# A change to a kernel

A Trainium2 kernel in Tile for eight cores. Each change is traced through the code before it is run; then its result is given, and at the end why.

## The inputs

From the reference program:

~~~python
D_MODEL = 1024
BATCH = 1
SEQ = 512
DEPTH = 1
HEAD_DIM = 64
RWKV_WIDTH = D_MODEL // 2
MOBA_WIDTH = D_MODEL - RWKV_WIDTH
RWKV_HEADS = RWKV_WIDTH // HEAD_DIM
MOBA_HEADS = MOBA_WIDTH // HEAD_DIM
DECAY_RANK = 32
AAA_RANK = 32
GATE_RANK = 96
GN_EPS = 64e-5
L2_EPS = 1e-12
MOBA_BLOCK = 256
MOBA_TOPK = 3
Q_CHUNK = 128
N_GROUPS = 4
EXPERTS_PER_GROUP = 8
D_EXPERT = 256
EXPERT_TOPK = 2
LN_EPS = 1e-5
DEEPNORM_ALPHA = float((2 * DEPTH) ** 0.25)
DEEPNORM_BETA = float((8 * DEPTH) ** -0.25)
NEG_INF = -1e30
RWKV_SPLITS = (RWKV_WIDTH, RWKV_WIDTH, RWKV_WIDTH, DECAY_RANK, AAA_RANK, GATE_RANK)
MOBA_SPLITS = (MOBA_WIDTH, MOBA_WIDTH, MOBA_WIDTH)
RWKV_COLS = sum(RWKV_SPLITS)
IN_COLS = RWKV_COLS + sum(MOBA_SPLITS)
kernel_name = "rwkv7_moba_hier_moe_deepnorm"
_drawn_inputs = setup_float32
def setup_float32(seed: int = 0) -> dict:
    key = jax.random.key(0)
    ks = jax.random.split(key, 32)
    f32 = jnp.float32
    D = D_MODEL
    nrm = lambda k, shape, s: jax.random.normal(k, shape, f32) * s
    return {
        "x": nrm(ks[0], (BATCH, SEQ, D), 1.0),
        "w_in": nrm(ks[1], (D, IN_COLS), D ** -0.5),
        "mu_shift": jax.random.uniform(ks[2], (RWKV_COLS,), f32),
        "w0": nrm(ks[3], (RWKV_WIDTH,), 0.5),
        "w_lora_up": nrm(ks[4], (DECAY_RANK, RWKV_WIDTH), 0.1 * DECAY_RANK ** -0.5),
        "a0": nrm(ks[5], (RWKV_WIDTH,), 0.1),
        "a_lora_up": nrm(ks[6], (AAA_RANK, RWKV_WIDTH), 0.1 * AAA_RANK ** -0.5),
        "g_lora_up": nrm(ks[7], (GATE_RANK, RWKV_WIDTH), GATE_RANK ** -0.5),
        "k_k": 0.85 + nrm(ks[8], (RWKV_WIDTH,), 0.05),
        "k_a": 1.0 + nrm(ks[9], (RWKV_WIDTH,), 0.05),
        "r_k": nrm(ks[10], (RWKV_HEADS, HEAD_DIM), 0.1),
        "gn_w": 1.0 + nrm(ks[11], (RWKV_WIDTH,), 0.01),
        "gn_b": nrm(ks[12], (RWKV_WIDTH,), 0.01),
        "w_out": nrm(ks[13], (D, D), DEEPNORM_BETA * D ** -0.5),
        "ln1_g": 1.0 + nrm(ks[14], (D,), 0.01),
        "ln1_b": nrm(ks[15], (D,), 0.01),
        "w_group": nrm(ks[16], (D, N_GROUPS), D ** -0.5),
        "b_group": nrm(ks[17], (N_GROUPS,), 0.01),
        "w_expert": nrm(ks[18], (D, N_GROUPS * EXPERTS_PER_GROUP), D ** -0.5),
        "b_expert": nrm(ks[19], (N_GROUPS * EXPERTS_PER_GROUP,), 0.01),
        "w1_exp": nrm(ks[20], (N_GROUPS, EXPERTS_PER_GROUP, D, D_EXPERT), D ** -0.5),
        "w3_exp": nrm(ks[21], (N_GROUPS, EXPERTS_PER_GROUP, D, D_EXPERT), D ** -0.5),
        "w2_exp": nrm(ks[22], (N_GROUPS, EXPERTS_PER_GROUP, D_EXPERT, D), DEEPNORM_BETA * D_EXPERT ** -0.5),
        "ln2_g": 1.0 + nrm(ks[23], (D,), 0.01),
        "ln2_b": nrm(ks[24], (D,), 0.01),
    }
def setup_float32(seed=0):
    import zlib
    import numpy as np
    out = dict(_drawn_inputs(seed))
    spreads = {}
    factors = {'w_lora_up': 8.0,
     'a0': 3.434,
     'a_lora_up': 4.569,
     'k_k': 8.0,
     'k_a': 3.345,
     'gn_w': 8.0,
     'gn_b': 8.0,
     'ln1_g': 3.723,
     'ln1_b': 3.895,
     'b_group': 8.0,
     'b_expert': 6.824,
     'ln2_g': 5.815,
     'ln2_b': 5.697}
    for name, (base, spread) in spreads.items():
        noise = np.random.default_rng([zlib.crc32(name.encode()), seed]).standard_normal(out[name].shape)
        drawn = base * np.exp(spread * noise) if base else spread * noise
        out[name] = __import__('jax').numpy.asarray(drawn.astype(out[name].dtype))
    for name, factor in factors.items():
        out[name] = (out[name] * factor).astype(out[name].dtype)
    return out
def setup_inputs():
    return {k: jnp.asarray(v).astype(jnp.bfloat16) for k, v in setup_float32(0).items()}
~~~

## The kernel

This version passes the check below.

~~~python
import contextlib
import math
import ml_dtypes
import numpy as np
import concourse.bass as bass
import concourse.tile as tile
from concourse import mybir
F32 = mybir.dt.float32
BF = mybir.dt.bfloat16
ACT = mybir.ActivationFunctionType
ALU = mybir.AluOpType
AX = mybir.AxisListType
GROUPS = [list(range(8))]
ALPHA = float(2 ** 0.25)
CDEC = 0.5 * math.exp(-0.5)
CAP = 64
def input_shard_spec():
    ax = ("core_a", "core_b", "hbm")
    return {
        "w0": (ax,), "a0": (ax,), "k_k": (ax,), "k_a": (ax,),
        "gn_w": (ax,), "gn_b": (ax,), "r_k": (ax, None),
        "w_lora_up": (None, ax), "a_lora_up": (None, ax), "g_lora_up": (None, ax),
        "w1_exp": (("core_a", "core_b"), "hbm", None, None),
        "w3_exp": (("core_a", "core_b"), "hbm", None, None),
        "w2_exp": (("core_a", "core_b"), "hbm", None, None),
    }
def _consts():
    p = np.arange(128)
    q64 = p % 64
    c64 = np.arange(64)
    e = {}
    e["id"] = np.eye(128)
    e["id2"] = q64[:, None] == c64[None]
    e["ones"] = np.ones((128, 64))
    f = {}
    f["j1"] = 0.5 * (q64[:, None] == q64[None])
    f["pa"] = ALPHA * np.eye(128)
    b = {}
    b["mle"] = q64[:, None] <= c64[None]
    b["mlt"] = q64[:, None] < c64[None]
    b["mL"] = q64[:, None] > c64[None]
    rs = np.ones((128, 4, 64))
    rs[:, :, 0] = 0
    b["rst"] = rs.reshape(128, 256)
    b["cm"] = np.where(p[None] > p[:, None], -1e30, 0.0)
    b["su"] = p[:, None] < p[None]
    b["on"] = np.ones((128, 128))
    d = np.zeros((128, 2, 32))
    for h in range(2):
        d[:, h, h * 16:(h + 1) * 16] = (p % 16)[:, None] == np.arange(16)[None]
    b["dl"] = d.reshape(128, 64)
    al, ad = ALPHA, np.zeros((128, 3, 128))
    for m in range(3):
        w = float(np.float32(al).astype(ml_dtypes.bfloat16))
        ad[:, m] = w * np.eye(128)
        al -= w
    b["ad"] = ad.reshape(128, 384)
    t = np.arange(512)
    hi, lo = (t // 16) * 16, t % 16
    ka = np.zeros((8, 4, 512))
    for h in range(8):
        sl = 2.0 ** (-(h + 1))
        ka[h] = np.stack([sl * hi, sl * lo, sl * np.ones(512), sl * np.ones(512)])
    qa = np.stack([np.ones(512), np.ones(512), -hi, -lo])
    def pack(d, dt):
        off, arrs, o = {}, [], 0
        for k, v in d.items():
            v = np.asarray(v, np.float32)
            off[k] = (o, v.shape[1])
            o += v.shape[1]
            arrs.append(v)
        return np.concatenate(arrs, 1).astype(dt), off
    fa, fo = pack(f, np.float32)
    ea, eo = pack(e, np.float32)
    ba, bo = pack(b, ml_dtypes.bfloat16)
    return fa, fo, ea, eo, ba, bo, ka.astype(ml_dtypes.bfloat16), qa.astype(ml_dtypes.bfloat16)
def kernel(tc: tile.TileContext, ins: dict, outs: list) -> None:
    nc = tc.nc
    x = ins["x"][0]
    w_in = ins["w_in"]
    out = outs[0][0]
    fa, fo, ea, eo, ba, bo, ka, qa = _consts()
    idd = nc.inline_tensor(np.eye(128).astype(ml_dtypes.bfloat16), name="id_tab")
    io = np.broadcast_to(np.arange(1, CAP + 1)[None, :, None], (128, CAP, 16)).reshape(128, CAP * 16)
    iod = nc.inline_tensor(io.astype(ml_dtypes.bfloat16), name="io_tab")
    ced = nc.inline_tensor(ea, name="ce_tab")
    cfd = nc.inline_tensor(fa, name="cf_tab")
    cbd = nc.inline_tensor(ba, name="cb_tab")
    kad = nc.inline_tensor(ka, name="ka_tab")
    qad = nc.inline_tensor(qa, name="qa_tab")
    mm = nc.tensor.matmul
    V, S, G = nc.vector, nc.scalar, nc.gpsimd
    with tc.sbuf_pool(name="sp", bufs=1) as sp, contextlib.ExitStack() as es:
        ph1 = tc.sbuf_pool(name="sb1", bufs=1)
        sb = ph1.__enter__()
        pools = [tc.psum_pool(name="psa", bufs=3), tc.psum_pool(name="psb", bufs=2), tc.psum_pool(name="pse", bufs=2), tc.psum_pool(name="psc", bufs=1)]
        pa_, pb_, pe_, pc_ = [p.__enter__() for p in pools]
        def mkps(pool, nm):
            return lambda shape=(128, 512), dt=F32: pool.tile(list(shape), dt, name=nm, tag=nm)
        ps, psf, psq, pst = mkps(pa_, "ps"), mkps(pb_, "pf"), mkps(pe_, "pq"), mkps(pc_, "pt")
        pid = nc.sync.partition_id()
        XS = sb.tile([128, 4, 1024], BF, name="XS")
        IDB = sp.tile([128, 128], BF, name="IDB")
        CB = sp.tile([128, ba.shape[1]], BF, name="CB")
        IO = sp.tile([128, CAP * 16], BF, name="IO")
        CE = sp.tile([128, ea.shape[1]], F32, name="CE")
        CF = sp.tile([128, fa.shape[1]], F32, name="CF")
        W = sb.tile([128, 8, 544], BF, name="W")
        cb = lambda k: CB[:, bo[k][0]:bo[k][0] + bo[k][1]]
        cf = lambda k: CF[:, fo[k][0]:fo[k][0] + fo[k][1]]
        ce = lambda k: CE[:, eo[k][0]:eo[k][0] + eo[k][1]]
        idb = IDB[:]
        wv = w_in.rearrange("(k p) c -> p k c", p=128)
        xv = x.rearrange("(i p) c -> p i c", p=128)
        mu = ins["mu_shift"]
        PV = sb.tile([32, 128], BF, name="PV")
        J_WA, J_R, J_K, J_V, J_W0, J_A0, J_KK, J_KA, _ = range(9)
        V.memset(PV[:], 0.0)
        wu = sb.tile([128, 512], BF, name="wu")
        V.memset(wu[:], 0.0)
        wa = sb.tile([1, 8], F32, name="wa")
        V.memset(wa[:], 0.0)
        WLb = sb.tile([64, 64], BF, name="WLb")
        PV2 = sb.tile([32, 128], BF, name="PV2")
        V.memset(PV2[:], 0.0)
        nc.sync.dma_start(out=XS[:, 0:2, :], in_=xv[:, 0:2, :])
        nc.sync.dma_start(out=IDB[:], in_=idd[:, :])
        nc.sync.dma_start(out=XS[:, 2:4, :], in_=xv[:, 2:4, :])
        S.dma_start(out=PV[6:7, 0:64], in_=ins["k_k"][:].unsqueeze(0))
        S.dma_start(out=PV[7:8, 0:64], in_=ins["k_a"][:].unsqueeze(0))
        S.activation(wa[:], wa[:], ACT.Exp)
        S.dma_start(out=W[:, :, 0:64], in_=wv[:, :, 1536:1600])
        WL = sb.tile([128, 64], F32, name="WL")
        WG = sb.tile([96, 64], F32, name="WG")
        Ka = sb.tile([68, 512], BF, name="Ka")
        Qa = sb.tile([68, 512], BF, name="Qa")
        GNW = sb.tile([128, 64], F32, name="GNW")
        GNB = sb.tile([128, 64], F32, name="GNB")
        XO = sp.tile([128, 512], BF, name="XO")
        WO = sp.tile([128, 8, 1024], BF, name="WO")
        LNB = sp.tile([128, 4, 512], BF, name="LNB")
        LG = sp.tile([16, 128], BF, name="LG")
        GBT = sp.tile([128, 16], F32, name="GBT")
        WR = sp.tile([128, 8, 36], F32, name="WR")
        BR = sp.tile([1, 36], F32, name="BR")
        W1 = [sp.tile([128, 8, 256], BF, name=f"W1_{e}") for e in range(4)]
        W3 = [sp.tile([128, 8, 256], BF, name=f"W3_{e}") for e in range(4)]
        W2 = [sp.tile([128, 2, 1024], BF, name=f"W2_{e}") for e in range(4)]
        def small_loads():
            G.dma_start(out=PV[0:1, 0:64], in_=mu[1536:1600].unsqueeze(0))
            for r, nme in ((4, "w0"), (5, "a0")):
                G.dma_start(out=PV[r:r + 1, 0:64], in_=ins[nme][:].unsqueeze(0))
            G.dma_start(out=WLb[0:32, :], in_=ins["w_lora_up"][:, :])
            G.dma_start(out=WLb[32:64, :], in_=ins["a_lora_up"][:, :])
            G.dma_start(out=PV2[0:1, 0:64], in_=ins["r_k"][:, :])
            G.dma_start(out=PV2[1:2, 0:96], in_=mu[1600:1696].unsqueeze(0))
            G.dma_start(out=WG[:], in_=ins["g_lora_up"][:, :])
            G.dma_start(out=GNW[:], in_=ins["gn_w"][:].partition_broadcast(128))
            G.dma_start(out=GNB[:], in_=ins["gn_b"][:].partition_broadcast(128))
        def router_loads():
            G.dma_start(out=WR[:, :, 0:4], in_=ins["w_group"].rearrange("(k p) c -> p k c", p=128))
            G.dma_start(out=WR[:, :, 4:36], in_=ins["w_expert"].rearrange("(k p) c -> p k c", p=128))
            G.dma_start(out=BR[:, 0:4], in_=ins["b_group"][:].unsqueeze(0))
            G.dma_start(out=BR[:, 4:36], in_=ins["b_expert"][:].unsqueeze(0))
        nc.sync.dma_start(out=PV[1:4, 0:64], in_=mu[0:1536].rearrange("(a b) -> a b", a=3)[:, bass.ds(pid * 64, 64)])
        nc.sync.dma_start(out=W[:, :, 160:224], in_=wv[:, :, bass.ds(pid * 64 + 512, 64)])
        nc.sync.dma_start(out=W[:, :, 224:288], in_=wv[:, :, bass.ds(pid * 64, 64)])
        nc.sync.dma_start(out=W[:, :, 288:352], in_=wv[:, :, bass.ds(pid * 64 + 1024, 64)])
        nc.sync.dma_start(out=CE[:], in_=ced[:, :])
        nc.sync.dma_start(out=CB[:], in_=cbd[:, :])
        for j in range(3):
            nc.sync.dma_start(out=W[:, :, 352 + j * 64:416 + j * 64], in_=wv[:, :, bass.ds(pid * 64 + 1696 + 512 * j, 64)])
        nc.sync.dma_start(out=W[:, :, 64:160], in_=wv[:, :, 1600:1696])
        for j, nme in enumerate(("ln1_g", "ln1_b")):
            nc.sync.dma_start(out=LG[j * 8:(j + 1) * 8, :], in_=ins[nme].rearrange("(k p) -> k p", p=128))
        nc.sync.dma_start(out=Qa[64:68, :], in_=qad[:, :])
        nc.sync.dma_start(out=Ka[64:68, :], in_=kad[bass.ds(pid, 1), :, :].rearrange("o r c -> (o r) c"))
        for h in range(2):
            nc.sync.dma_start(out=XO[h * 64:(h + 1) * 64, :], in_=x[bass.ds(pid * 64, 64), h * 512:(h + 1) * 512])
        nc.sync.dma_start(out=CF[:], in_=cfd[:, :])
        nc.sync.dma_start(out=IO[:], in_=iod[:, :])
        wov = ins["w_out"].rearrange("(b r p) n -> b p r n", b=2, p=64)
        for b in range(2):
            nc.sync.dma_start(out=WO[b * 64:(b + 1) * 64, :, :], in_=wov[b])
        for j, nme in enumerate(("ln1_g", "ln1_b", "ln2_g", "ln2_b")):
            for h in range(2):
                nc.sync.dma_start(out=LNB[h * 64:(h + 1) * 64, j, :], in_=ins[nme][h * 512:(h + 1) * 512].partition_broadcast(64))
        for e in range(4):
            nc.sync.dma_start(out=W1[e][:], in_=ins["w1_exp"][0, e].rearrange("(k p) f -> p k f", p=128))
            nc.sync.dma_start(out=W3[e][:], in_=ins["w3_exp"][0, e].rearrange("(k p) f -> p k f", p=128))
        def late_loads():
            for e in range(4):
                nc.sync.dma_start(out=W2[e][:], in_=ins["w2_exp"][0, e].rearrange("(k p) d -> p k d", p=128))
        Yr = sp.tile([128, 8, 2, 64], BF, name="Yr")
        HG = [sp.tile([128, 8, 256], BF, name=f"HG{j}") for j in range(2)]
        GR = sp.tile([128, 4, 4], F32, name="GR")
        PR = [sp.tile([128, 4, 2, 256], BF, name=f"PR{j}") for j in range(2)]
        OG = [sp.tile([128, 8, 256], BF, name=f"OG{j}") for j in range(2)]
        Yrf = Yr[:].rearrange("p s b c -> p s (b c)")
        PRf = [t[:].rearrange("p i h c -> p (i h c)") for t in PR]
        cc = es.enter_context(tc.collective(
            replica_groups=GROUPS, sems=8,
            shared_outs=[Yrf, HG[0][:], HG[1][:], GR[:], PRf[0], PRf[1], OG[0][:], OG[1][:]]))
        def send(k, dst, src, **kw):
            inc = cc.remote_dma_broadcast_einops(dst, src, remote_sem=cc.sems[k], **kw)
            cc.wait_inc(cc.sems[k], inc, acquire=[dst])
        halves = [slice(0, 64), slice(64, 128)]
        HP = [(i, a) for i in range(4) for a in range(2)]
        ENG = mybir.EngineType
        ms1 = tc.manual_schedule(engines={ENG.PE, ENG.Activation, ENG.DVE, ENG.Pool})
        ms1.__enter__()
        xT = sb.tile([128, 8, 576], BF, name="xT")
        DP = sb.tile([128, 4, 65], F32, name="DP")
        mh = sp.tile([128, 4], F32, name="mh")
        V.memset(xT[:, :, 0:1], 0.0)
        V.memset(DP[:, :, 0:1], 1.0)
        V.memset(mh[:], -0.5)
        pw = ps()
        for _ in range(9):
            mm(pw[:], wu[:, 0:128], wu[:], start=True, stop=True)
        small_loads()
        for i in range(4):
            tp = (ps if i < 3 else psq)((128, 8, 128), BF)
            for k in range(8):
                nc.tensor.transpose(tp[:, k, :], XS[:, i, k * 128:(k + 1) * 128], idb)
            V.tensor_copy(xT[:, 0:5, 1 + i * 128:129 + i * 128], tp[:, 0:5, :])
            S.copy(xT[:, 5:8, 1 + i * 128:129 + i * 128], tp[:, 5:8, :])
        def par_proj(c0):
            t = ps((128, 4, 65))
            for k in range(8):
                for a in range(2):
                    rhs = xT[:, k, a * 64:a * 64 + 512].rearrange("p (i c) -> p i c", c=128)[:, :, 0:65]
                    mm(t[a * 64:(a + 1) * 64, :, :], W[:, k, c0:c0 + 64], rhs, start=(k == 0), stop=(k == 7))
            return t
        def mix_a(p, j, name):
            t = sb.tile([128, 4, 64], F32, name=name)
            S.activation(t[:], p[:, :, 1:65], ACT.Identity, scale=col(OM, j))
            return t
        def mix_b(t, p, j):
            V.scalar_tensor_tensor(t[:], p[:, :, 0:64], col(PT, j), t[:], op0=ALU.mult, op1=ALU.add)
        col = lambda t, j, n=128: t[0:n, j:j + 1]
        PT = sb.tile([128, 32], F32, name="PT")
        OM = sb.tile([128, 32], F32, name="OM")
        PH = sb.tile([128, 32], F32, name="PH")
        OH = sb.tile([128, 32], F32, name="OH")
        V.tensor_copy(PV[0:8, 64:128], PV[0:8, 0:64])
        pt = psf((128, 32), BF)
        nc.tensor.transpose(pt[:], PV[:], idb[0:32, 0:32])
        V.tensor_copy(PT[:], pt[:])
        V.tensor_scalar(OM[:], PT[:], -1.0, 1.0, op0=ALU.mult, op1=ALU.add)
        V.tensor_scalar(PH[:], PT[:], 0.5, None, op0=ALU.mult)
        V.tensor_scalar(OH[:], PT[:], -0.5, 1.0, op0=ALU.mult, op1=ALU.add)
        for a in range(2):
            V.tensor_copy(WL[halves[a], :], WLb[:])
        pA = par_proj(0)
        pk = par_proj(160)
        LA = mix_a(pA, J_WA, "LA")
        mix_b(LA, pA, J_WA)
        LT = sb.tile([128, 4, 64], F32, name="LT")
        S.activation(LT[:], LA[:], ACT.Tanh)
        pr = par_proj(224)
        kx = mix_a(pk, J_K, "kx")
        mix_b(kx, pk, J_K)
        za = [psf((128, 4, 64)), psf((128, 4, 64))]
        for q in range(2):
            for a in range(2):
                qs = slice(a * 64 + q * 32, a * 64 + q * 32 + 32)
                mm(za[q][halves[a], :, :], WL[qs, :], (LT, LA)[q][qs, :, :], start=True, stop=True,
                   tile_position=(a * 64 + q * 32, a * 64))
        pv = par_proj(288)
        tz = sb.tile([128, 256], F32, name="tz")
        ta = sb.tile([128, 4, 64], F32, name="ta")
        S.activation(tz[:], za[0][:], ACT.Tanh, bias=col(PH, J_W0), scale=0.5)
        V.tensor_scalar(tz[:], tz[:], 1.0, None, op0=ALU.add)
        sq = sb.tile([128, 4, 64], F32, name="sq")
        S.activation(sq[:], kx[:], ACT.Square, scale=col(PT, J_KK))
        S.activation(ta[:], za[1][:], ACT.Tanh, bias=col(PH, J_A0), scale=0.5)
        Lc = sb.tile([128, 256], F32, name="Lc")
        V.tensor_tensor_scan(Lc[:], cb("rst"), tz[:], 0.0, op0=ALU.mult, op1=ALU.add)
        na = sb.tile([128, 4, 64], F32, name="na")
        kt = sb.tile([128, 4, 64], F32, name="kt")
        bb = sb.tile([128, 4, 64], F32, name="bb")
        KP = sb.tile([128, 4, 64], F32, name="KP")
        G.tensor_scalar(na[:], ta[:], -0.5, -0.5, op0=ALU.mult, op1=ALU.add)
        G.tensor_tensor(bb[:], kx[:], na[:], op=ALU.mult)
        G.tensor_scalar(kt[:], ta[:], col(PH, J_KA), col(OH, J_KA), op0=ALU.mult, op1=ALU.add)
        G.tensor_tensor(KP[:], kx[:], kt[:], op=ALU.mult)
        GD = sb.tile([96, 512], F32, name="GD")
        GA = sb.tile([128, 4, 64], F32, name="GA")
        GB = sb.tile([128, 4, 64], F32, name="GB")
        rk = sb.tile([128, 4, 64], F32, name="rk")
        bs = sb.tile([128, 4], F32, name="bs")
        PT2 = sb.tile([128, 2], F32, name="PT2")
        OM2 = sb.tile([128, 1], F32, name="OM2")
        Yh = sp.tile([128, 8, 2, 64], BF, name="Yh")
        Vm = sb.tile([128, 4, 64], BF, name="Vm")
        VV = sb.tile([128, 4, 64], F32, name="VV")
        t_ = {}
        def qk_mm(h):
            if h == 0:
                t_["c"] = psq()
            for k in (2 * h, 2 * h + 1):
                mm(t_["c"][:], W[:, k, 352:480], xT[:, k, 1:513], start=(k == 0), stop=(k == 7))
        def qk_ev():
            S.activation(Qa[0:64, :], t_["c"][0:64, :], ACT.Copy, scale=0.125)
            S.copy(Ka[0:64, :], t_["c"][64:128, :])
        def vm_mm(h):
            if h == 0:
                t_["vm"] = psq((128, 4, 64))
            for i in (h,):
                for k in range(8):
                    mm(t_["vm"][:, i, :], xT[:, k, 1 + i * 128:129 + i * 128], W[:, k, 480:544], start=(k == 0), stop=(k == 7))
        def vm_ev():
            S.copy(Vm[:], t_["vm"][:])
        def gd_mm(h):
            if h == 0:
                t_["gd"] = pst()
            for k in (2 * h, 2 * h + 1):
                mm(t_["gd"][0:96, :], W[:, k, 64:160], xT[:, k, 1:513], start=(k == 0), stop=(k == 7))
        def par2():
            V.tensor_copy(PV2[0:1, 64:128], PV2[0:1, 0:64])
            p = psf((128, 32), BF)
            nc.tensor.transpose(p[:], PV2[:], idb[0:32, 0:32])
            V.tensor_copy(PT2[:], p[:, 0:2])
            V.tensor_scalar(OM2[:], PT2[:, 1:2], -1.0, 1.0, op0=ALU.mult, op1=ALU.add)
        def par3():
            p = psf((128, 16), BF)
            nc.tensor.transpose(p[:], LG[:], idb[0:16, 0:16])
            V.tensor_copy(GBT[:], p[:])
        def gd_a():
            S.activation(GD[:], t_["gd"][0:96, :], ACT.Identity, scale=OM2[0:96, :])
        def gd_b():
            V.scalar_tensor_tensor(GD[:, 1:512], t_["gd"][0:96, 0:511], PT2[0:96, 1:2], GD[:, 1:512], op0=ALU.mult, op1=ALU.add)
        def gd_c():
            S.activation(GD[:], GD[:], ACT.Tanh, scale=0.5)
            G.tensor_scalar(GD[:], GD[:], 0.5, 0.5, op0=ALU.mult, op1=ALU.add)
        def score(i):
            n = (i + 1) * 128
            sc = t_["sc", i] = psq()
            mm(sc[:, 0:n], Qa[:, i * 128:(i + 1) * 128], Ka[:, 0:n], start=True, stop=False)
            mm(sc[:, i * 128:n], idb, cb("cm"), start=False, stop=True)
        def rmax(i):
            n = (i + 1) * 128
            mx = t_["mx", i] = sb.tile([128, 1], F32, name=f"mx{i}")
            V.reduce_max(mx[:], t_["sc", i][:, 0:n], axis=AX.X)
            V.tensor_scalar(mx[:], mx[:], -1.0, None, op0=ALU.mult)
        def expo(i):
            n = (i + 1) * 128
            Pp = t_["P", i] = sb.tile([128, 512], BF, name=f"Pp{i}")
            sm = t_["sm", i] = sb.tile([128, 1], F32, name=f"sm{i}")
            S.activation(Pp[:, 0:n], t_["sc", i][:, 0:n], ACT.Exp, bias=t_["mx", i][:], accum_out=sm[:])
        def rscale(i):
            n = (i + 1) * 128
            Pp, sm = t_["P", i], t_["sm", i]
            V.reciprocal(sm[:], sm[:])
            G.tensor_scalar(Pp[:, 0:n], Pp[:, 0:n], sm[:], 0.0, op0=ALU.mult, op1=ALU.add)
        def flip(i):
            tp = t_["tp", i] = psq((128, 4, 128), BF)
            for j in range(i + 1):
                nc.tensor.transpose(tp[:, j, :], t_["P", i][:, j * 128:(j + 1) * 128], idb)
        def pcopy(i):
            Pq = t_["Pq", i] = sb.tile([128, 4, 128], BF, name=f"Pq{i}")
            S.copy(Pq[:, 0:i + 1, :], t_["tp", i][:, 0:i + 1, :])
        def pv_mm(i):
            ty = t_["ty", i] = psq((128, 2, 64))
            for j in range(i + 1):
                mm(ty[64:128, :, :], Vm[:, j, :], t_["Pq", i][:, j, :], start=(j == 0), stop=(j == i))
        def put(i):
            ty = t_["ty", i]
            S.copy(Yh[64:128, 2 * i:2 * i + 2, 0, :], ty[64:128])
            V.tensor_tensor(Yh[64:128, 2 * i:2 * i + 2, 1, :], ty[64:128], Yh[64:128, 2 * i:2 * i + 2, 0, :], op=ALU.subtract)
        def gate_pg():
            t_["g"] = psf((128, 4, 64))
            for i in range(4):
                mm(t_["g"][:, i, :], GD[:, i * 128:(i + 1) * 128], WG[:], start=True, stop=True)
        def gate_pb():
            t_["b"] = psf((128, 4))
            for i, a in HP:
                hs = halves[a]
                mm(t_["b"][hs, i:i + 1], rk[hs, i, :], PT2[hs, 0:1], start=True, stop=True)
        def gate_bs():
            S.copy(bs[:], t_["b"][:])
        def gate_ga():
            V.tensor_tensor(GA[:], t_["g"][:], GNW[:].unsqueeze(1).to_broadcast([128, 4, 64]), op=ALU.mult)
        def gate_gb():
            G.tensor_tensor(GB[:], VV[:], bs[:].unsqueeze(2).to_broadcast([128, 4, 64]), op=ALU.mult)
            G.tensor_tensor(GB[:], GB[:], GNB[:].unsqueeze(1).to_broadcast([128, 4, 64]), op=ALU.add)
        def gate_gc():
            V.tensor_tensor(GB[:], GB[:], t_["g"][:], op=ALU.mult)
        rr = mix_a(pr, J_R, "rr")
        n2 = ps((128, 4))
        for i, a in HP:
            hs = halves[a]
            mm(n2[hs, i:i + 1], sq[hs, i, :], ce("ones")[hs, 0:1], start=True, stop=True)
        qk_mm(0)
        qk_mm(1)
        DI = sb.tile([128, 4, 64], F32, name="DI")
        Lv = Lc[:].rearrange("p (i c) -> p i c", c=64)
        S.activation(DP[:, :, 1:65], Lv, ACT.Exp, scale=-CDEC)
        S.activation(DI[:], Lv, ACT.Exp, scale=CDEC)
        rn = sb.tile([128, 4], F32, name="rn")
        V.tensor_scalar(rn[:], n2[:], 1e-24, None, op0=ALU.max)
        V.reciprocal(rn[:], rn[:])
        dg = sb.tile([128, 4, 64], F32, name="dg")
        id24 = ce("id2").unsqueeze(1).to_broadcast([128, 4, 64])
        V.tensor_tensor(dg[:], id24, rn[:].unsqueeze(2).to_broadcast([128, 4, 64]), op=ALU.mult)
        nb = ps((128, 4, 64))
        for a in range(2):
            hs = halves[a]
            mm(nb[hs, :, :], ce("ones")[hs, :], dg[hs, :, :], start=True, stop=True)
        RA = sb.tile([128, 4, 2, 64], F32, name="RA")
        KB = sb.tile([128, 4, 2, 64], F32, name="KB")
        V.scalar_tensor_tensor(RA[:, :, 1, :], kx[:], col(PT, J_KK), DP[:, :, 0:64], op0=ALU.mult, op1=ALU.mult)
        V.scalar_tensor_tensor(bb[:], bb[:], col(PT, J_KK), DI[:], op0=ALU.mult, op1=ALU.mult)
        V.tensor_tensor(KB[:, :, 1, :], bb[:], nb[:], op=ALU.mult)
        qk_mm(2)
        vv = mix_a(pv, J_V, "vv")
        DS = sb.tile([128, 4], F32, name="DS")
        for a in range(2):
            S.copy(DS[halves[1 - a], :], DP[halves[a], :, 64])
        MLT = cb("mlt").unsqueeze(1).to_broadcast([128, 4, 64])
        MLE = cb("mle").unsqueeze(1).to_broadcast([128, 4, 64])
        mLb = cb("mL").unsqueeze(1).to_broadcast([128, 4, 64])
        pNt = ps((128, 4, 64))
        pN = ps((128, 4, 64))
        for i, a in HP:
            mm(pNt[halves[a], i, :], KB[halves[a], i, 1, :], RA[halves[a], i, 1, :], start=True, stop=True)
        for i, a in HP:
            mm(pN[halves[a], i, :], RA[halves[a], i, 1, :], KB[halves[a], i, 1, :], start=True, stop=True)
        mix_b(rr, pr, J_R)
        P = sb.tile([128, 4, 64], BF, name="P0")
        PTt = sb.tile([128, 4, 64], BF, name="PT0")
        NT = sb.tile([128, 4, 64], F32, name="NT")
        TB = sb.tile([128, 4, 64], BF, name="TB0")
        V.tensor_tensor(PTt[:], pNt[:], MLT, op=ALU.mult)
        V.tensor_tensor(P[:], pN[:], mLb, op=ALU.mult)
        V.tensor_tensor(NT[:], pNt[:], MLT, op=ALU.mult)
        G.tensor_tensor(TB[:], NT[:], id24, op=ALU.add)
        G.tensor_tensor(rk[:], rr[:], KP[:], op=ALU.mult)
        router_loads()
        qk_mm(3)
        qk_ev()
        V.tensor_tensor(KB[:, :, 0, :], KP[:], DI[:], op=ALU.mult)
        V.tensor_tensor(RA[:, :, 0, :], rr[:], DP[:, :, 1:65], op=ALU.mult)
        NA = sb.tile([128, 4, 64], F32, name="NA")
        MRB = sb.tile([128, 4, 64], F32, name="MRB")
        MRK = sb.tile([128, 4, 64], F32, name="MRK")
        KT = sb.tile([128, 4, 2, 64], F32, name="KT")
        RH = sb.tile([128, 4, 2, 64], F32, name="RH")
        st_ = {}
        def tr_v():
            st_["v"] = psf((128, 4, 64))
            for i, a in HP:
                mm(st_["v"][halves[a], i, :], vv[halves[a], i, :], ce("id2")[halves[a], :], start=True, stop=True)
        def tr_v2():
            S.copy(VV[:], st_["v"][:])
        def tr(src, j, dst, e):
            def f():
                st_[dst] = psf((128, 4, 64))
                for i, a in HP:
                    mm(st_[dst][halves[a], i, :], src[halves[a], i, j, :], ce("id2")[halves[a], :], start=True, stop=True)
            return f
        def mat(nm, kj, rj):
            def f():
                st_[nm] = psf((128, 4, 64))
                for i, a in HP:
                    mm(st_[nm][halves[a], i, :], KB[halves[a], i, kj, :], RA[halves[a], i, rj, :], start=True, stop=True)
            return f
        def zrhs():
            st_["z"] = psf((128, 4, 64))
            for i, a in HP:
                mm(st_["z"][halves[a], i, :], NA[halves[a], i, :], VV[halves[a], i, :], start=True, stop=True)
        def ev(fn):
            return fn
        pT = pst((128, 4, 64))
        def t_init():
            for a in range(2):
                hs = halves[a]
                mm(pT[hs, :, :], ce("id2")[hs, :], NT[hs, :, :], start=True, stop=False, skip_group_check=True)
                mm(pT[hs, :, :], IDB[hs, hs], IDB[hs, hs].unsqueeze(1).to_broadcast([64, 4, 64]), start=False, stop=False, skip_group_check=True)
        def powers(lv, P, PTt):
            p1t = ps((128, 4, 64)) if lv < 5 else None
            p1 = ps((128, 4, 64))
            if lv < 5:
                for i, a in HP:
                    mm(p1t[halves[a], i, :], P[halves[a], i, :], PTt[halves[a], i, :], start=True, stop=True)
            for i, a in HP:
                mm(p1[halves[a], i, :], PTt[halves[a], i, :], P[halves[a], i, :], start=True, stop=True)
            Pn = sb.tile([128, 4, 64], BF, name=f"P{lv}")
            PTn = sb.tile([128, 4, 64], BF, name=f"PX{lv}") if lv < 5 else None
            if lv < 5:
                V.tensor_copy(PTn[:], p1t[:])
            S.copy(Pn[:], p1[:])
            return Pn, PTn
        def grow(lv, Pl, TB):
            for i, a in HP:
                mm(pT[halves[a], i, :], Pl[halves[a], i, :], TB[halves[a], i, :], start=False, stop=(lv == 5), skip_group_check=True)
            if lv < 5:
                TBn = sb.tile([128, 4, 64], BF, name=f"TB{lv}")
                S.copy(TBn[:], pT[:])
                return TBn
        P1, PT1 = powers(1, P, PTt)
        t_init()
        par2()
        par3()
        mix_b(vv, pv, J_V)
        vm_mm(0)
        P2, PT2_ = powers(2, P1, PT1)
        TB = grow(1, P1, TB)
        vm_mm(1)
        mat("na", 0, 1)()
        P3, PT3 = powers(3, P2, PT2_)
        TB = grow(2, P2, TB)
        V.tensor_tensor(NA[:], st_["na"][:], MLT, op=ALU.mult)
        tr_v()
        tr_v2()
        vm_mm(2)
        vm_mm(3)
        vm_ev()
        P4, PT4 = powers(4, P3, PT3)
        TB = grow(3, P3, TB)
        zrhs()
        tr(RA, 1, "k", 0)()
        S.copy(RH[:, :, 1, :], st_["z"][:])
        score(3)
        P5, _ = powers(5, P4, PT4)
        V.tensor_copy(RH[:, :, 0, :], st_["k"][:])
        TB = grow(4, P4, TB)
        tr(KB, 1, "kb", 0)()
        rmax(3)
        grow(5, P5, TB)
        expo(3)
        rscale(3)
        TT = sb.tile([128, 4, 64], F32, name="TT")
        S.copy(TT[:, 0:2], pT[:, 0:2])
        V.tensor_copy(TT[:, 2:4], pT[:, 2:4])
        V.tensor_copy(KT[:, :, 1, :], st_["kb"][:])
        tr(KB, 0, "kk", 0)()
        score(2)
        S.copy(KT[:, :, 0, :], st_["kk"][:])
        XX = sb.tile([128, 4, 2, 64], F32, name="XX")
        pxs = [ps((128, 2, 2, 64)), ps((128, 2, 2, 64))]
        for i, a in HP:
            mm(pxs[i // 2][halves[a], i % 2, :, :], TT[halves[a], i, :], RH[halves[a], i, :, :], start=True, stop=True)
        S.copy(XX[:, 0:2], pxs[0][:])
        V.tensor_copy(XX[:, 2:4], pxs[1][:])
        gd_mm(0)
        gd_mm(1)
        mat("rb", 1, 0)()
        flip(3)
        rmax(2)
        expo(2)
        rscale(2)
        pcopy(3)
        GT = sb.tile([128, 4, 64], F32, name="GT")
        QT = sb.tile([128, 4, 64], F32, name="QT")
        HH = sb.tile([128, 4, 64], F32, name="HH")
        for b in range(2):
            ph_ = ps((128, 2, 64))
            pg = ps((128, 2, 64))
            for j in range(2):
                i = 2 * b + j
                for a in range(2):
                    mm(pg[halves[a], j, :], XX[halves[a], i, 0, :], KT[halves[a], i, 1, :], start=True, stop=True)
            for j in range(2):
                i = 2 * b + j
                for a in range(2):
                    hs, ho = halves[a], halves[1 - a]
                    mm(ph_[ho, j, :], KT[hs, i, 0, :], VV[hs, i, :], start=True, stop=False)
                    mm(ph_[ho, j, :], KT[hs, i, 1, :], XX[hs, i, 1, :], start=False, stop=True)
            bl = slice(2 * b, 2 * b + 2)
            if b == 1:
                gd_mm(2)
            V.tensor_tensor(GT[:, bl], pg[:], id24[:, bl], op=ALU.add)
            V.tensor_tensor(HH[:, bl], ph_[:], DS[:, bl].unsqueeze(2).to_broadcast([128, 2, 64]), op=ALU.mult)
        Ss = [None, HH[halves[1], 0, :]] + [None] * 6
        def step(c):
            i, a = c // 2, c % 2
            hs, ho = halves[a], halves[1 - a]
            nx = sb.tile([128, 64], F32, name=f"S{c + 1}")
            pc = ps((128, 64))
            mm(pc[ho, :], GT[hs, i, :], Ss[c], start=True, stop=True)
            V.scalar_tensor_tensor(nx[ho, :], pc[ho, :], DS[ho, i:i + 1], HH[ho, i, :], op0=ALU.mult, op1=ALU.add)
            Ss[c + 1] = nx[ho, :]
        pys = {}
        def py_b(i):
            py = pys[i] = ps((128, 64))
            for a in range(2):
                hs = halves[a]
                c = 2 * i + a
                mm(py[hs, :], MRK[hs, i, :], VV[hs, i, :], start=True, stop=False)
                mm(py[hs, :], MRB[hs, i, :], XX[hs, i, 1, :], start=False, stop=(c == 0))
                if c > 0:
                    mm(py[hs, :], QT[hs, i, :], Ss[c], start=False, stop=True)
        mvs, rss, ycs, tys = {}, {}, {}, {}
        def gn_a(i):
            st = sb.tile([128, 6], F32, name=f"st{i}")
            mv = mvs[i] = sb.tile([128, 2], F32, name=f"mv{i}")
            rs = rss[i] = sb.tile([128, 1], F32, name=f"rs{i}")
            yc = ycs[i] = sb.tile([128, 64], F32, name=f"yc{i}")
            V.bn_stats(st[:], pys[i][:])
            V.bn_aggr(mv[:], st[:])
            V.tensor_scalar(rs[:], mv[:, 1:2], 64e-5, None, op0=ALU.add)
            G.tensor_tensor(rs[:], rs[:], mh[:, 0:1], op=ALU.pow)
            V.scalar_tensor_tensor(yc[:], pys[i][:], mv[:, 0:1], GA[:, i, :], op0=ALU.subtract, op1=ALU.mult)
        def gn_b(i):
            V.scalar_tensor_tensor(ycs[i][:], ycs[i][:], rss[i][:], GB[:, i, :], op0=ALU.mult, op1=ALU.add)
        def gn_t(i):
            ty = tys[i] = psf((64, 2, 64))
            nc.tensor.transpose(ty[:].rearrange("p a c -> p (a c)"), ycs[i][:], ce("id"))
        def gn_c(i):
            S.copy(Yh[0:64, 2 * i:2 * i + 2, 0, :], tys[i][:])
            V.tensor_tensor(Yh[0:64, 2 * i:2 * i + 2, 1, :], tys[i][:], Yh[0:64, 2 * i:2 * i + 2, 0, :], op=ALU.subtract)
        step(1)
        V.tensor_tensor(MRB[:], st_["rb"][:], MLE, op=ALU.mult)
        gd_mm(3)
        gd_a()
        mat("rk", 0, 0)()
        step(2)
        gd_b()
        gd_c()
        score(1)
        pq = psf((128, 4, 64))
        for i, a in HP:
            mm(pq[halves[a], i, :], XX[halves[a], i, 0, :], MRB[halves[a], i, :], start=True, stop=True)
        step(3)
        V.tensor_tensor(MRK[:], st_["rk"][:], MLE, op=ALU.mult)
        flip(2)
        rmax(1)
        expo(1)
        rscale(1)
        pv_mm(3)
        pcopy(2)
        step(4)
        V.tensor_tensor(QT[:], pq[:], RA[:, :, 0, :], op=ALU.add)
        gate_pb()
        score(0)
        gate_bs()
        put(3)
        gate_gb()
        step(5)
        gate_pg()
        rmax(0)
        expo(0)
        rscale(0)
        py_b(0)
        pv_mm(2)
        gate_ga()
        flip(1)
        step(6)
        pcopy(1)
        py_b(1)
        gate_gc()
        gn_a(0)
        put(2)
        gn_a(1)
        pv_mm(1)
        py_b(2)
        flip(0)
        gn_b(0)
        pcopy(0)
        put(1)
        gn_t(0)
        gn_a(2)
        gn_b(1)
        py_b(3)
        gn_t(1)
        pv_mm(0)
        gn_c(0)
        gn_a(3)
        gn_c(1)
        gn_b(2)
        gn_t(2)
        put(0)
        gn_b(3)
        gn_t(3)
        gn_c(2)
        gn_c(3)
        Yhf = Yh[:].rearrange("p s b c -> p s (b c)")
        send(0, Yrf, Yhf, rearrange="R p S c -> S p R c")
        for p in reversed(pools):
            p.__exit__(None, None, None)
        ph1.__exit__(None, None, None)
        ps = mkps(es.enter_context(tc.psum_pool(name="psd", bufs=8, reuse_waits="tile")), "pd")
        late_loads()
        sb = es.enter_context(tc.sbuf_pool(name="sb2", bufs=1, reuse_waits="tile"))
        J = range(2)
        cj = lambda j: slice(j * 256, (j + 1) * 256)
        LNBj = lambda n, j: LNB[:, n, cj(j)]
        zb = sb.tile([128, 512], BF, name="zb")
        V.memset(zb[:], 0.0)
        def warm(n, pw=None):
            if pw is None:
                pw = ps()
            for _ in range(n):
                mm(pw[:], zb[:, 0:128], zb[:], start=True, stop=True)
        po = [ps((128, 256)) for _ in J]
        ad = cb("ad").rearrange("p (m c) -> p m c", m=3)
        for j in J:
            for m in range(3):
                mm(po[j][:], ad[:, m, :], XO[:, cj(j)], start=(m == 0), stop=False, skip_group_check=True)
        GW = sb.tile([128, 8, 36], F32, name="GW")
        BW = sb.tile([128, 8, 36], F32, name="BW")
        G72 = sb.tile([128, 72], F32, name="G72")
        G.tensor_tensor(GW[:], WR[:], GBT[:, 0:8].unsqueeze(2).to_broadcast([128, 8, 36]), op=ALU.mult)
        G.tensor_tensor(BW[:], WR[:], GBT[:, 8:16].unsqueeze(2).to_broadcast([128, 8, 36]), op=ALU.mult)
        V.reduce_sum(G72[:, 0:36], GW[:].rearrange("p k c -> p c k"), axis=AX.X)
        V.reduce_sum(G72[:, 36:72], BW[:].rearrange("p k c -> p c k"), axis=AX.X)
        warm(2)
        for j in J:
            for r in range(8):
                for b in range(2):
                    for h in range(2):
                        mm(po[j][h * 64:(h + 1) * 64, :], Yr[:, r, b, :], WO[:, r, h * 512 + j * 256:h * 512 + (j + 1) * 256],
                           start=False, stop=(r == 7 and b == 1), skip_group_check=True)
        pgw = ps()
        mm(pgw[0:64, 0:72], ce("ones"), G72[:], start=True, stop=False)
        mm(pgw[0:64, 36:72], ce("ones")[0:1, :], BR[:], start=False, stop=True)
        h0 = sb.tile([128, 512], F32, name="h0")
        class LN:
            def __init__(self, nm, src, n):
                self.src, self.n = src, n
                self.st = sb.tile([128, 2, 6], F32, name=nm + "st")
                self.mv = sb.tile([128, 2], F32, name=nm + "mv")
                self.m2 = sb.tile([128, 1], F32, name=nm + "m2")
                self.ms = sb.tile([128, 2], F32, name=nm + "ms")
                self.t = sb.tile([128, 512], F32, name=nm + "t")
            def stats(self, j):
                V.bn_stats(self.st[:, j, :], self.src[j][:])
            def mean(self):
                mv = self.mv
                V.bn_aggr(mv[:], self.st[:])
                V.scalar_tensor_tensor(mv[:, 1:2], mv[:, 0:1], mv[:, 0:1], mv[:, 1:2], op0=ALU.mult, op1=ALU.add)
                self.pj = ps((128, 2))
                mm(self.pj[:], cf("j1"), mv[:], start=True, stop=True)
            def rstd(self):
                V.tensor_copy(self.ms[:], self.pj[:])
                V.tensor_tensor(self.m2[:], self.ms[:, 0:1], self.ms[:, 0:1], op=ALU.mult)
                V.scalar_tensor_tensor(self.m2[:], self.ms[:, 1:2], 1e-5, self.m2[:], op0=ALU.add, op1=ALU.subtract)
                G.tensor_tensor(self.m2[:], self.m2[:], mh[:, 0:1], op=ALU.pow)
            def center(self, j):
                V.scalar_tensor_tensor(self.t[:, cj(j)], self.src[j][:], self.ms[:, 0:1], LNBj(self.n, j), op0=ALU.subtract, op1=ALU.mult)
            def out(self, dst, j):
                V.scalar_tensor_tensor(dst, self.t[:, cj(j)], self.m2[:], LNBj(self.n + 1, j), op0=ALU.mult, op1=ALU.add)
        L1 = LN("l1", po, 0)
        hT = sb.tile([128, 4, 2, 64], F32, name="hT")
        ptr = [ps((128, 2, 2, 64)) for _ in J]
        L1.stats(0)
        S.copy(h0[:, cj(0)], po[0][:])
        L1.stats(1)
        S.copy(h0[:, cj(1)], po[1][:])
        for j in J:
            for q in J:
                nc.tensor.transpose(ptr[j][:, q, :, :].rearrange("p a c -> p (a c)"), h0[:, (j * 2 + q) * 128:(j * 2 + q + 1) * 128], ce("id"))
            S.copy(hT[:, j * 2:j * 2 + 2], ptr[j][:])
        L1.mean()
        L1.rstd()
        NS = sb.tile([64, 72], F32, name="NS")
        S.activation(NS[:, 0:36], pgw[0:64, 0:36], ACT.Copy, scale=-1.0)
        S.copy(NS[:, 36:72], pgw[0:64, 36:72])
        L1.center(0)
        L1.center(1)
        plg = ps((64, 36))
        for q in range(4):
            for h in range(2):
                mm(plg[:], hT[:, q, h, :], GW[:, h * 4 + q, :], start=(q == 0 and h == 0), stop=(q == 3 and h == 1))
        pgx = [ps((128, 2, 4, 64)) for _ in range(4)]
        for k2 in range(4):
            warm(2, pgx[k2][:].rearrange("p a e s -> p (a e s)"))
        hb = [sb.tile([128, 256], BF, name=f"hb{j}") for j in J]
        def hout(j):
            L1.out(hb[j][:], j)
            send(1 + j, HG[j][:], hb[j][:], repeat="R (k q) c -> S (R q) k c", sizes={"q": 16})
        lg = sb.tile([64, 36], F32, name="lg")
        hout(0)
        V.scalar_tensor_tensor(lg[:], NS[:, 0:36], L1.ms[0:64, 0:1], plg[:], op0=ALU.mult, op1=ALU.add)
        hout(1)
        V.scalar_tensor_tensor(lg[:], lg[:], L1.m2[0:64, :], NS[:, 36:72], op0=ALU.mult, op1=ALU.add)
        t8 = lambda nme, n=1: sb.tile([64, n], F32, name=nme)
        gm, ng, gs, oh, ge, eg, m8, sl, th_, gt = t8("gm"), t8("ng"), t8("gs"), t8("oh", 4), t8("ge", 4), t8("eg", 32), t8("m8", 8), t8("sl", 32), t8("thr", 32), t8("gt", 32)
        V.reduce_max(gm[:], lg[:, 0:4], axis=AX.X)
        V.tensor_scalar(oh[:], lg[:, 0:4], gm[:], 1e30, op0=ALU.is_equal, op1=ALU.mult)
        V.scalar_tensor_tensor(eg[:].rearrange("p (g e) -> p g e", g=4), oh[:].unsqueeze(2).to_broadcast([64, 4, 8]), -1e30,
                               lg[:, 4:36].rearrange("p (g e) -> p g e", g=4), op0=ALU.add, op1=ALU.add)
        V.max(m8[:], eg[:])
        G.tensor_scalar(ng[:], gm[:], -1.0, 0.0, op0=ALU.mult, op1=ALU.add)
        S.activation(ge[:], lg[:, 0:4], ACT.Exp, bias=ng[:], accum_out=gs[:])
        hm = t8("hm")
        V.tensor_scalar(hm[:], m8[:, 1:2], m8[:, 0:1], -0.5, op0=ALU.add, op1=ALU.mult)
        S.activation(th_[:], eg[:], ACT.Tanh, bias=hm[:])
        V.reciprocal(gs[:], gs[:])
        V.tensor_scalar(sl[:], eg[:], m8[:, 1:2], gs[:], op0=ALU.is_ge, op1=ALU.mult)
        V.scalar_tensor_tensor(gt[:], th_[:], 1.0, sl[:], op0=ALU.add, op1=ALU.mult)
        send(3, GR[:], gt[:].rearrange("p (s e) -> p s e", s=8), rearrange="R (i q) S e -> S (R q) i e", sizes={"q": 16})
        hf = sb.tile([128, 512], F32, name="hf")
        for j in J:
            L1.out(hf[:, cj(j)], j)
        mk = sb.tile([128, 16], BF, name="mk")
        GRf = GR[:].rearrange("p i e -> p (i e)")
        V.tensor_scalar(mk[:], GRf, 0.0, None, op0=ALU.is_gt)
        pps = ps()
        mm(pps[:, 0:16], cb("su"), mk[:], start=True, stop=False)
        for i in range(3):
            rhs = mk[:, i * 4:i * 4 + 4].unsqueeze(1).to_broadcast([128, 3 - i, 4])
            mm(pps[:, (i + 1) * 4:16].rearrange("p (i e) -> p i e", e=4), cb("on"), rhs, start=False, stop=(i == 2))
        tp1 = sb.tile([128, 16], BF, name="tp1")
        V.scalar_tensor_tensor(tp1[:], pps[:, 0:16], 1.0, mk[:], op0=ALU.add, op1=ALU.mult)
        SE = [sb.tile([128, CAP, 4], BF, name=f"SE{i}") for i in range(4)]
        SG = [sb.tile([128, CAP, 4], BF, name=f"SG{i}") for i in range(4)]
        iov = IO[:].rearrange("p (s m) -> p s m", m=16)
        XG = sb.tile([128, 8, 4, 64], BF, name="XG")
        for i in range(4):
            V.tensor_tensor(SE[i][:], iov[:, :, i * 4:(i + 1) * 4], tp1[:, i * 4:(i + 1) * 4].unsqueeze(1).to_broadcast([128, CAP, 4]), op=ALU.is_equal)
        Gh = sb.tile([128, 16], BF, name="Gh")
        V.tensor_scalar(Gh[:], GRf, 0.25, None, op0=ALU.mult)
        for i in range(4):
            V.tensor_tensor(SG[i][:], SE[i][:], Gh[:, i * 4:(i + 1) * 4].unsqueeze(1).to_broadcast([128, CAP, 4]), op=ALU.mult)
        for i in range(4):
            rhs = SE[i][:].rearrange("p s e -> p e s")
            for k in range(8):
                h, q = k // 4, k % 4
                mm(pgx[k // 2][:, k % 2, :, :], HG[q // 2][:, h * 4 + i, (q % 2) * 128:(q % 2 + 1) * 128], rhs,
                   start=False, stop=(i == 3), skip_group_check=True)
        for k2 in range(4):
            (V.tensor_copy if k2 % 2 == 0 else S.copy)(XG[:, k2 * 2:k2 * 2 + 2, :, :], pgx[k2][:])
        SGT = sb.tile([128, 2, 4, 128], BF, name="SGT")
        psg = ps((128, 2, 4, 128), BF)
        for u in range(2):
            for i in range(4):
                for e2_ in range(2):
                    nc.tensor.transpose(psg[e2_ * 64:(e2_ + 1) * 64, u, i, :], SG[i][:, :, u * 2 + e2_], idb)
        HD = sb.tile([128, 4, 2, 64], BF, name="HD")
        YG = sb.tile([128, 2, 2, 512], BF, name="YG")
        for u in range(2):
            p1 = ps((128, 2, 2, 64))
            p3 = ps((128, 2, 2, 64))
            for (pt1, Wx) in ((p1, W1), (p3, W3)):
                for e2_ in range(2):
                    e = u * 2 + e2_
                    for f in range(2):
                        for k in range(8):
                            mm(pt1[:, e2_, f, :], Wx[e][:, k, f * 128:(f + 1) * 128], XG[:, k, e, :], start=(k == 0), stop=(k == 7))
            if u == 0:
                S.copy(SGT[:], psg[:])
            th = sb.tile([128, 2, 2, 64], F32, name=f"th{u}")
            S.activation(th[:], p1[:], ACT.Tanh, scale=0.5)
            V.scalar_tensor_tensor(th[:], th[:], 1.0, p1[:], op0=ALU.add, op1=ALU.mult)
            V.tensor_tensor(HD[:, u * 2:u * 2 + 2, :, :], th[:], p3[:], op=ALU.mult)
        for j in J:
            for u in range(2):
                p2 = ps()
                for f in range(2):
                    for e2_ in range(2):
                        e = u * 2 + e2_
                        rhs = W2[e][:, f, :].rearrange("p (h j c) -> p j h c", h=2, j=2)[:, j, :, :]
                        mm(p2[e2_ * 64:(e2_ + 1) * 64, :], HD[:, e, f, :], rhs, start=(f == 0), stop=(f == 1))
                (V.tensor_copy if u == 0 else S.copy)(YG[:, u, j, :], p2[:])
        PO = [sb.tile([128, 4, 2, 256], BF, name=f"PO{j}") for j in J]
        for j in J:
            for i in range(4):
                pc = ps()
                for u in range(2):
                    mm(pc[:], SGT[:, u, i, :], YG[:, u, j, :], start=(u == 0), stop=(u == 1))
                (V.tensor_copy if i % 2 == 0 else S.copy)(PO[j][:, i, :, :].rearrange("p h c -> p (h c)"), pc[:])
            send(4 + j, PRf[j], PO[j][:].rearrange("p i h c -> p (i h c)"), rearrange="R (S q) c -> S (R q) c")
        pf = [ps((128, 256)) for _ in J]
        for j in J:
            mm(pf[j][:], cf("pa"), hf[:, cj(j)], start=True, stop=False, skip_group_check=True)
        dl = cb("dl").rearrange("p (h m) -> p h m", h=2)
        L2 = LN("l2", pf, 2)
        for j in J:
            for i in range(4):
                for h in range(2):
                    c0 = h * 64 + (i // 2) * 32
                    mm(pf[j][c0:c0 + 32, :], dl[:, i % 2, :], PR[j][:, i, h, :],
                       start=False, stop=(i == 3), tile_position=(0, c0), skip_group_check=True)
            L2.stats(j)
        L2.mean()
        L2.rstd()
        L2.center(0)
        L2.center(1)
        ob = [sb.tile([128, 256], BF, name=f"ob{j}") for j in J]
        for j in J:
            L2.out(ob[j][:], j)
            send(6 + j, OG[j][:], ob[j][:], repeat="R p c -> S p R c")
        ov_ = out.rearrange("(r p) (h j c) -> h j p r c", r=8, h=2, j=2)
        for j in J:
            for h in range(2):
                (nc.sync, nc.scalar)[h].dma_start(out=ov_[h, j], in_=OG[j][h * 64:(h + 1) * 64, :, :])
        ms1.__exit__(None, None, None)
~~~

## The check

Each version is built for the chip and then run in the instruction-level simulator with its race detector on. The run must end, and the outputs must be finite and agree with the reference within bounds. A version can fail by a data race, a semaphore race, a deadlock, NaN or inf, wrong values, a read of memory that it has not written, or a refusal by the build. The simulator fills memory that was never written with NaN and refuses most reads of bytes that still belong to an earlier tile. Tile gives a tile its slot at its first write; tiles of one tag take their slots in the order in which the code first writes them, while other ready work may be reordered; a deadlock over slots is found when the kernel is built.

## Change 1, to the kernel above

~~~diff
--- before.py
+++ after.py
@@ -5,6 +5,8 @@
 import concourse.bass as bass
 import concourse.tile as tile
 from concourse import mybir
+from concourse.libnrt import PhysicalAddress
+from concourse.replica_groups import get_dma_mask_from_physical, logical_to_physical_core_id
 F32 = mybir.dt.float32
 BF = mybir.dt.bfloat16
 ACT = mybir.ActivationFunctionType
@@ -882,7 +884,16 @@
         ob = [sb.tile([128, 256], BF, name=f"ob{j}") for j in J]
         for j in J:
             L2.out(ob[j][:], j)
-            send(6 + j, OG[j][:], ob[j][:], repeat="R p c -> S p R c")
+        for arm in tc.SwitchCoreId([mybir.EngineType.Pool], n=256):
+            rank = arm.logical % 8
+            chip = [logical_to_physical_core_id(arm.logical - rank + r, arm.node_id_4) for r in range(8)]
+            root = PhysicalAddress.from_phys(chip[0], node_id=arm.node_id_4)
+            for j in J:
+                cc.remote_dma(OG[j][:, rank, :], ob[j][:], remote_sem=cc.sems[6 + j], pid=root.pnc, routing_id=root.rid,
+                              dma_engine_mask=get_dma_mask_from_physical(chip[rank], chip[0]))
+            if rank == 0:
+                for j in J:
+                    cc.wait_inc(cc.sems[6 + j], sum(bin(get_dma_mask_from_physical(c, chip[0])).count("1") for c in chip), acquire=[OG[j][:]])
         ov_ = out.rearrange("(r p) (h j c) -> h j p r c", r=8, h=2, j=2)
         for j in J:
             for h in range(2):
~~~

### Trace

1. The diff, hunk by hunk.
   - Imports: `PhysicalAddress`, `get_dma_mask_from_physical` and `logical_to_physical_core_id`. No buffer is touched.
   - Tail: `send(6 + j, OG[j][:], ob[j][:], repeat="R p c -> S p R c")` is removed from the `for j in J` loop. `L2.out(ob[j][:], j)` stays.
   - Added: a `tc.SwitchCoreId` over Pool with n=256. Each arm issues two `cc.remote_dma` calls from `ob[j]` into `OG[j][:, rank, :]` at `chip[0]`, on `cc.sems[6 + j]`. Only the arm with `rank == 0` calls `cc.wait_inc(..., acquire=[OG[j][:]])`.
   - Unchanged: the four output DMAs that read `OG[j][h * 64:(h + 1) * 64, :, :]`. No PSUM bank, pool tag or tile shape changes.

2. Shapes. `ob[j]` is [128, 256] BF, 512 bytes per partition. `OG[j]` is [128, 8, 256] BF, 4096 bytes per partition, and `OG[j][:, rank, :]` is [128, 256].
   - rank 0 takes bytes 0 to 511 of each partition.
   - rank 3 takes bytes 1536 to 2047.
   - rank 7 takes bytes 3584 to 4095.
   The eight slices are disjoint and fill the tile. The removed pattern `R p c -> S p R c` also placed sender R at index R of dim 1, so the layout at the root matches what `ov_` expects (`r` as the fourth dim, 8). Shapes close.

3. Are the operands legal? Source and destination are both bf16 SBUF, so there is no PSUM access and no cast. The partition is dim 0 on both sides and steps one row. No transpose runs next to these writes, so the skill's hang between crossbar transposes and remote writes does not arise. The transposes in the kernel are `nc.tensor.transpose`, on the PE array.

4. Who is the root? For logical id 11, `rank = 11 % 8 = 3`, and `chip` covers logical ids `11 - 3 + r`, that is 8 to 15, so `chip[0]` is the core for logical 8. For logical id 0, rank is 0 and `chip` is 0 to 7. For logical 7, rank is 7 with the same `chip`. With `GROUPS = [list(range(8))]` the run uses ids 0 to 7, so every arm taken targets logical core 0. The root also sends to itself in its own arm, so its slice 0 is written.

5. Semaphore count at the root. Each sender's `dma_engine_mask` comes from `get_dma_mask_from_physical(chip[rank], chip[0])`. The wait sums the population count of that mask over `c in chip`, which includes `chip[0]` itself. If a remote DMA increments once per engine in its mask, the total is exactly that sum. The skill's DMA page says each participating engine's last descriptor posts +1, which fits the form. Whether `remote_dma` adds the increment in just this unit lies in a method not printed, so the point stays open with no sign of a fault.

6. Can `sems[6]` and `sems[7]` be mixed up? `sems=8` gives indices 0 to 7. Earlier sends use 0, 1, 2, 3, 4 and 5, and the tail uses 6 for j=0 and 7 for j=1. Each has one wait at the root, for the sum over all eight senders, so no partial count is waited on and no other increment can meet it. On cores 1 to 7 nothing increments these two semaphores and nothing waits on them. No semaphore race or hang follows.

7. Does each remote DMA start after `ob[j]` is complete? `L2.out(ob[j][:], j)` is a Vector write, and the remote DMA names `ob[j][:]` as its source, so the tile dependency orders them. Both j are computed before the switch. That costs time only. `ob` is not rewritten afterwards.

8. Can a peer write the root's `OG` too early? `OG` is in `shared_outs`, is allocated once in `sp` and is used for nothing before the tail. The root reads it only after `wait_inc` with `acquire=[OG[j][:]]`. No conflicting access at the root is printed.

9. Who writes `OG` on cores 1 to 7? The removed broadcast had S as a destination axis: each sender R delivered to every receiver S, and each core waited inside `send`. Now every `remote_dma` has `pid=root.pnc, routing_id=root.rid`, which is core 0 alone.
   - Core 0 receives 8 slices per j.
   - Core 3 receives 0 slices, and its own `ob` goes to core 0, not into its own `OG`.
   - Core 7 receives 0 slices.
   No memset or other write of `OG` exists: its name appears in its allocation, in `shared_outs`, in the tail transfer and in the output DMA.

10. Is the output DMA limited to the root? The lines `for j in J: for h in range(2): (nc.sync, nc.scalar)[h].dma_start(out=ov_[h, j], in_=OG[j][h * 64:(h + 1) * 64, :, :])` stand outside the switch, at the indentation of `ov_`. Every core runs them. On core 3, `OG[0][0:64, :, :]` is [64, 8, 256] of SBUF bytes that nothing has written, and all four DMAs together put such bytes over that core's whole `out`. The simulator fills those bytes with NaN, so seven of the eight cores carry NaN into `out`.

11. Could these bytes hold another tile's data instead? `sp` stays open for the whole kernel and `OG` has its own names `OG0` and `OG1` with bufs=1, so no earlier tile held the slot. The content is the NaN fill and not stale finite data.

12. Does the check look at those cores? `input_shard_spec` shards inputs only, and `out` is written whole by each core in the earlier code, so the output is replicated. If only core 0's copy is compared and a DMA may carry NaN on the other cores, the version can pass, since core 0's copy is complete by steps 2 to 8. The check's text demands finite outputs and names no root core, so this stays the main doubt.

13. Weighing. The root path appears sound, with the increment unit in step 5 left open. The fault on cores 1 to 7 holds on every schedule: a never-written `OG` is copied to `out`. It can be named as an unwritten read or as NaN. Because the simulator marks such memory by filling it with NaN, the expected first sign is NaN in an output or in the DMA that carries it. The forecast is a failure by NaN, with a real chance of a pass if only the root's output counts.

Verdict before the run: it produces NaN or inf (chance of passing: 36 in 100).

### Result

The version read memory that it had not written, or went out of bounds.

~~~text
concourse.bass_interp.WorkerFailure: Worker process crashed during simulation: 2 (exit code 1), 3 (exit code 1), 4 (exit code 1), 5 (exit code 1), 6 (exit code 1), 7 (exit code 1), 8 (exit code 1)
Worker 2 raised RuntimeError: Attempt to read data for sbuf tensor OG0_204 (id: 49) accessed memory that's uninitialized
(The other workers' errors are in this exception's `raised`, and on stderr.)
~~~

## Trying a fix

Steps 9 and 10 already found it: workers 2 to 8 fit the seven cores other than the root, and `OG0_204` is `OG[0]`, read there by the unguarded output DMA with nothing written. A repair can supply every core's `OG`; forwarding from the root keeps the gather.

~~~diff
--- before.py
+++ after.py
@@ -895,4 +895,11 @@
                 for j in J:
                     cc.wait_inc(cc.sems[6 + j], sum(bin(get_dma_mask_from_physical(c, chip[0])).count("1") for c in chip), acquire=[OG[j][:]])
+                    for c in chip[1:]:
+                        peer = PhysicalAddress.from_phys(c, node_id=arm.node_id_4)
+                        cc.remote_dma(OG[j][:], OG[j][:], remote_sem=cc.sems[6 + j], pid=peer.pnc, routing_id=peer.rid,
+                                      dma_engine_mask=get_dma_mask_from_physical(chip[0], c))
+            else:
+                for j in J:
+                    cc.wait_inc(cc.sems[6 + j], bin(get_dma_mask_from_physical(chip[0], chip[rank])).count("1"), acquire=[OG[j][:]])
         ov_ = out.rearrange("(r p) (h j c) -> h j p r c", r=8, h=2, j=2)
         for j in J:
~~~

The root's forwards read `OG[j]` after the gather's count, and each other core's output DMA now waits for the forwarded tile, so every core reads written bytes and writes a whole `out`. The new risks are the increment per mask bit, which step 5 left open, the different totals per arm, which the join pads, and one tile named as both source and remote destination. A pass is somewhat more likely than not. Chance of passing: 57 in 100.

The patched version passed the check.

The run confirms that the patched version passes the check; it was not run on a chip. The patch cures the fault: the gather at the root stays, and the root's forwards fill `OG` on the seven other cores. It gives up delivery to one core alone, and a peer's copy, its own slice included, now waits for the whole gather. Whether the comparison reads every core's `out` stays unproven.

## Why change 1 failed

A count declared in one arm is padded at the join, and padding moves no data: a dependent after the join is released on every core, but only the destination of the pushes has bytes. Before the change the removed `send` pushed each slice to all eight cores. The refusal of the read is a simulator rule; on a chip the peers would likely store leftover bytes, with the root's `out` unaffected by this fault.

The trace in hindsight. The forecast was right that the version fails and on which cores, but not in the form: it expected NaN, and the read itself was refused. Steps 9 and 10 decided it.

Step 10, "seven of the eight cores carry NaN into `out`", and step 13, "the expected first sign is NaN in an output or in the DMA that carries it", are false: the workers stopped at the read.

Step 6, "nothing increments these two semaphores and nothing waits on them", is false for cores 1 to 7: the output DMAs after the join wait for the largest count, and the join pads their arms.

Step 9, "each core waited inside `send`", is false: `cc.wait_inc` as called there only declares the count and holds no engine, and the later reads and writes of the buffer in `acquire` wait for it.

Step 12's possible pass is ruled out, since the read fails before any comparison. Step 5 rested on an unprinted method; the patched version, which keeps its sum, raises no objection to it.

To carry over. When a broadcast becomes a send to one root, check every read of the receive buffer that still runs on all cores: a count declared in the root's arm and padded at the join writes no bytes on the others.
